# A change to a kernel

A Trainium2 kernel in Tile. Each change is traced through the code before it is run; then its result is given, and at the end why.

## The inputs

From the reference program:

~~~python
D_MODEL = 1024
BATCH = 1
SEQ = 512
DEPTH = 2
MEM_LEN = 256
N_MIXERS = 2
N_RET_LAYERS = (DEPTH + 1) // 2
N_CONV_LAYERS = DEPTH // 2
MIX_WIDTH = 2 * D_MODEL
XATTN_HEADS = 4
XATTN_WIDTH = MIX_WIDTH // 4
XATTN_HEAD_DIM = XATTN_WIDTH // XATTN_HEADS
BRANCH_WIDTH = MIX_WIDTH - XATTN_WIDTH
RET_HEADS = 8
RET_QK_DIM = D_MODEL // RET_HEADS
RET_V_DIM = BRANCH_WIDTH // RET_HEADS
CHUNK = 128
CONV_WIDTH = 31
ROPE_BASE = 10000.0
EPS = 1e-6
RET_IN_WIDTH = 2 * D_MODEL + BRANCH_WIDTH + XATTN_WIDTH + MIX_WIDTH
CONV_IN_WIDTH = 2 * BRANCH_WIDTH + XATTN_WIDTH + MIX_WIDTH
kernel_name = "hybrid_retention_conformer_memxattn"
_drawn_inputs = setup_inputs
def setup_inputs(seed: int = 0) -> dict:
    key = jax.random.key(seed)
    ks = jax.random.split(key, 20)
    f32 = jnp.float32
    nrm = lambda k, shape, scale: jax.random.normal(k, shape, f32) * scale
    x = jax.random.normal(ks[0], (BATCH, SEQ, D_MODEL), f32)
    mem = jax.random.normal(ks[1], (BATCH, MEM_LEN, D_MODEL), f32)
    offset = jax.random.randint(ks[2], (BATCH, 1), 0, 1024, dtype=jnp.int32)
    positions = offset + jnp.arange(SEQ, dtype=jnp.int32)[None, :]
    return {
        "x": x,
        "mem": mem,
        "positions": positions,
        "mem_norm_g": 1.0 + nrm(ks[3], (D_MODEL,), 0.02),
        "w_mem_kv": nrm(ks[4], (D_MODEL, 2 * XATTN_WIDTH), D_MODEL ** -0.5),
        "norm_pre_g": 1.0 + nrm(ks[5], (DEPTH, D_MODEL), 0.02),
        "norm_post_g": 1.0 + nrm(ks[6], (DEPTH, D_MODEL), 0.02),
        "ret_w_in": nrm(ks[7], (N_RET_LAYERS, D_MODEL, RET_IN_WIDTH), D_MODEL ** -0.5),
        "ret_w_out": nrm(ks[8], (N_RET_LAYERS, MIX_WIDTH, D_MODEL), MIX_WIDTH ** -0.5),
        "conv_w_in": nrm(ks[9], (N_CONV_LAYERS, D_MODEL, CONV_IN_WIDTH), D_MODEL ** -0.5),
        "conv_dw_w": nrm(ks[10], (N_CONV_LAYERS, CONV_WIDTH, BRANCH_WIDTH), CONV_WIDTH ** -0.5),
        "conv_dw_b": nrm(ks[11], (N_CONV_LAYERS, BRANCH_WIDTH), 0.02),
        "conv_ln_g": 1.0 + nrm(ks[12], (N_CONV_LAYERS, BRANCH_WIDTH), 0.02),
        "conv_ln_b": nrm(ks[13], (N_CONV_LAYERS, BRANCH_WIDTH), 0.02),
        "conv_w_out": nrm(ks[14], (N_CONV_LAYERS, MIX_WIDTH, D_MODEL), MIX_WIDTH ** -0.5),
    }
def setup_inputs(seed=0):
    import zlib
    import numpy as np
    out = dict(_drawn_inputs(seed))
    spreads = {}
    factors = {'mem_norm_g': 8.0,
     'norm_post_g': 2.702,
     'conv_ln_g': 27.524,
     'conv_ln_b': 27.15,
     'conv_dw_b': 3.322}
    for name, (base, spread) in spreads.items():
        noise = np.random.default_rng([zlib.crc32(name.encode()), seed]).standard_normal(out[name].shape)
        drawn = base * np.exp(spread * noise) if base else spread * noise
        out[name] = __import__('jax').numpy.asarray(drawn.astype(out[name].dtype))
    for name, factor in factors.items():
        out[name] = (out[name] * factor).astype(out[name].dtype)
    return out
~~~

## The kernel

This version passes the check below. Parts that the changes do not touch are left out, as marked.

~~~python
import math
from contextlib import ExitStack
import numpy as np
import concourse.bass as bass
import concourse.tile as tile
from concourse import mybir
from concourse._compat import with_exitstack
F32 = mybir.dt.float32
F32R = mybir.dt.float32r
I32 = mybir.dt.int32
AF = mybir.ActivationFunctionType
ALU = mybir.AluOpType
# ... lines 13 to 15 left out
P = 128
S = 512
NT = S // P
D = 1024
KD = D // P
M = 256
NH = 8
DK = 128
DV = 192
XH = 4
BW = 1536
NB = BW // P
CW = 31
EPS = 1e-6
SCALE = 1.0 / math.sqrt(128.0)
G = 512
# ... lines 32 to 37 stand in the diff
    return round(v / step) * step
PI1 = _bits(TWO_PI, 2.0**-12)
PI2 = _bits(TWO_PI - PI1, 2.0**-24)
# ... lines 41 to 63 left out
TA = _turns(22)
TB = _turns(12)
@with_exitstack
# ... lines 67 to 73 stand in the diff
    uid = [0]
    def nm(s):
        uid[0] += 1
        return f"{s}_{uid[0]}"
    def mm_ps():
        return ps.tile([P, 512], F32, tag="mm", bufs=4, name=nm("mm"))
    def tp_ps():
        return ps.tile([P, 512], F32, tag="tp", bufs=2, name=nm("tp"))
    def acc_ps():
        return ps.tile([P, 512], F32, tag="acc", bufs=2, name=nm("acc"))
    def big(dt, shape):
        return gp.tile(shape, dt, tag="big", bufs=8, name=nm("big"))
    def w4(shape=(P, D), dt=F32):
        return gp.tile(list(shape), dt, tag="w4", bufs=4, name=nm("w4"))
    def tiny(shape):
        return gp.tile(shape, F32, tag="tiny", bufs=32, name=nm("tiny"))
    ident = gp.tile([P, P], F32, name="ident")
    ones = gp.tile([P, P], F32, name="ones")
# ... lines 92 to 95 left out
    taps = gp.tile([P, NB, CW], F32, name="taps")
    cvec = gp.tile([P, 3, NB], F32, name="cvec")
    x1d = dp.tile([S, D], F32, name="x1d")
    nc.gpsimd.memset(nhalf, -0.5)
    nc.gpsimd.memset(ones, 1.0)
# ... lines 101 to 142 stand in the diff
        nc.tensor.matmul(dst, lh, rh, start=start, stop=False)
        nc.tensor.matmul(dst, lh, rl, start=False, stop=False)
        nc.tensor.matmul(dst, ll, rh, start=False, stop=stop)
    def proj(hT, tok_major, evac, n=S):
        cnt = n // P if tok_major else 4
        acc, unit = [], []
        def chunk(u, a):
            if not acc:
                acc.extend(mm_ps() for _ in range(cnt))
            if a == 0:
                unit[:] = next_unit()
            hi, lo = unit
            for k in range(2):
                kt = 2 * u + k
                hs = hT(kt)
                if tok_major:
                    lhs = tuple(t[:, a * P:(a + 1) * P] for t in hs)
                    split3(acc[a], lhs, (hi[:, k, :], lo[:, k, :]), kt == 0, kt == 7)
                else:
# ... lines 162 to 184 stand in the diff
                                op0=ALU.mult, op1=ALU.add)
        r = tiny([P, width])
        nc.gpsimd.tensor_tensor(out=r, in0=v, in1=nhalf[:, :width], op=ALU.pow)
        return r
    def spread(col, dg, sp):
        for t in range(NT):
            nc.vector.tensor_scalar(out=dg[:, t * P:(t + 1) * P], in0=ident,
                                    scalar1=col[:, t:t + 1], scalar2=None, op0=ALU.mult)
        nc.tensor.matmul(sp, ones, dg, start=True, stop=True)
        return sp
# ... lines 195 to 197 left out
        ss = tiny([P, 1])
        nc.scalar.activation(out=junk, in_=xt, func=AF.Square, accum_out=ss)
        return ss
    def transp(pt, xs, kp, ts_=(0, 1)):
# ... lines 202 to 223 left out
    def make_hT():
        h = [[big(F32R, [P, 4, S]) for _ in range(2)] for _ in range(2)]
        def dst(half):
# ... lines 227 to 230 left out
        return dst, get
    nc.scalar.dma_start(out=ident, in_=c_eye)
    nc.scalar.dma_start(out=gcols, in_=g_cols.rearrange("p (a k) -> p a k", a=3))
    mts = [w4() for _ in range(2)]
    for c in range(2):
# ... lines 236 to 247 stand in the diff
        nc.tensor.matmul(warm[:, :P], ones, ones, start=True, stop=True)
    memT = [big(F32R, [P, KD, M]) for _ in range(2)]
    mget = lambda kt: tuple(m[:, kt, :] for m in memT)
    mem_T = lambda kp: lambda: transpose_split(mts, kp, gcols[:, 0], mget)
    mr = {}
    def mem_rstd():
# ... lines 254 to 259 left out
    def mk_T(a):
        pt = tp_ps()
        for h in range(XH):
            nc.tensor.transpose(pt[:, h * P:(h + 1) * P], kks[a][:, h * P:(h + 1) * P], ident)
        nc.vector.tensor_copy(out=mkT[:, :, a * P:(a + 1) * P],
# ... lines 265 to 283 stand in the diff
            pe = pes[t] = w4([P, XH, M])
            mx = tiny([P, XH])
            sm = tiny([P, XH])
            for hp in range(2):
                sc = tp_ps()
# ... lines 289 to 320 left out
        def av(t):
# ... lines 322 to 326 left out
            tok = slice(t * P, (t + 1) * P)
            g = gx[:, :, tok]
            nc.vector.tensor_tensor(out=g, in0=po.rearrange("p (h n) -> p h n", h=XH), in1=g,
                                    op=ALU.mult)
# ... lines 331 to 342 stand in the diff
        return lambda a, acc: nc.scalar.activation(out=dst[:, a, :], in_=acc, func=AF.Silu)
    def out_proj(yT, layer, res, finish, junk, sides, mids=()):
        gpo = gp.tile([P, D], F32, tag="gb", bufs=1, name=nm("gpo"))
        nc.sync.dma_start(out=gpo, in_=bcast(post_g[layer], D))
        ss = [tiny([P, 2]) for _ in range(NT)]
        hold, acc, w = {}, [], []
        def mms(t, j, w):
            k = j % 2
            split3(acc[t], tuple(y[:, t * P:(t + 1) * P] for y in yT(j)),
                   (w[0][:, k, :], w[1][:, k, :]), j == 0, j == 15)
        def sumsq(t, half):
            nc.scalar.activation(out=junk(), in_=acc[t], func=AF.Square,
                                 accum_out=ss[t][:, half:half + 1])
        def lead(half, u, t):
# ... lines 357 to 360 left out
            for j in (2 * u, 2 * u + 1):
                mms(t, j, w)
            if u == 7:
                if "o0" not in hold:
                    wide = gp.tile([P, 3, NT, G], F32, tag="wide", bufs=1, name=nm("o0"))
                    hold["o0"] = wide[:, 0]
# ... lines 367 to 403 stand in the diff
        zeta = lp.tile([P, NH], F32, name="zeta")
        inv = lp.tile([P, 1], F32, name="inv")
        cosT = lp.tile([P, S], F32, name="cosT")
        sinT = lp.tile([P, S], F32, name="sinT")
# ... lines 408 to 416 left out
        def rope_tables():
# ... lines 418 to 455 left out
            for hf in range(2):
                src = slice(hf * 64, hf * 64 + 64)
# ... lines 458 to 460 left out
                nc.vector.tensor_copy(out=sinT[0:64, tok], in_=sn[src])
                ts(sinT[64:128, tok], sn[src], -1.0, 1.0, ALU.mult, ALU.mult)
        xq, gx = big(F32, [P, XH, S]), None
        yx = None
# ... lines 465 to 473 stand in the diff
        weave(proj(hT, False, evac_silu(gx)))
        yx = [big(F32R, [P, XH, S]) for _ in range(2)]
        xa = xattn(xq, gx, yx)
        weave(proj(hT, True, evac_vb(1)),
# ... lines 478 to 490 left out
        qk, mxs = {}, {}
        def evac_qk(g):
            def evac(a, acc):
# ... lines 494 to 509 stand in the diff
                sc = tp_ps()
                for c in range(NT):
                    cc = slice(c * P, (c + 1) * P)
                    nc.tensor.matmul(sc[:, cc], k[:, cc], q[:, cc], start=True, stop=True)
# ... lines 514 to 559 stand in the diff
                r = tiny([P, NT])
                nc.gpsimd.tensor_tensor(out=r, in0=var, in1=nhalf[:, :NT], op=ALU.pow)
# ... lines 562 to 572 stand in the diff
            def evac(t, acc):
                sg = w2("ra", 2)
                nc.scalar.activation(out=sg, in_=acc, func=AF.Silu)
                vv = vb[:, t, c * G:(c + 1) * G]
                nc.vector.tensor_tensor(out=vv, in0=vv, in1=sg, op=ALU.mult)
            return evac
        ym = {}
        def y_T(ct):
# ... lines 581 to 587 stand in the diff
                                        ident)
                split_y(ym[c], j, pt, nc.vector)
            return go
        weave(proj(hT, True, evac_gate(0)), head_sides(3))
# ... lines 592 to 599 stand in the diff
                nxt["dst"], nxt["get"] = make_hT()
            nc.sync.dma_start(out=x1d[t * P:(t + 1) * P, :], in_=y)
            nxt[t] = normed(y)
        def x1_T(kp):
# ... lines 604 to 610 stand in the diff
            return lp.tile(list(shape), F32, tag=tag, bufs=bufs, name=nm(tag))
        PR = 5
        PAD = CW - 1
        NOFFS = [[0, 0], [8, 8], [9, 9], [9, 9], [9, 9], [9, 9]]
        cy = gp.tile([P, NB, S], F32, tag="wide", bufs=1, name="cy")
        gls = {}
        def evac_ug(g):
            keep = {}
            def evac(a, acc):
                if a % 2 == 0:
                    keep["u"] = acc
                    return
                gl = lp.tile([P, PAD + S], F32, tag="gl", bufs=8, name=nm("gl"))
                nc.gpsimd.memset(gl[:, :PAD], 0.0)
                nc.scalar.activation(out=gl[:, PAD:], in_=acc, func=AF.Sigmoid)
                nc.vector.tensor_tensor(out=gl[:, PAD:], in0=keep["u"], in1=gl[:, PAD:],
# ... lines 627 to 663 stand in the diff
            for kp in range(4):
                transp(late["pt"][kp], [nxt[2], None], kp, (0,))
        def x1_T3():
# ... lines 667 to 793 stand in the diff
    n = g.shape[1] // G
    return g.reshape(k // 256, 2, P, n, G).transpose(3, 0, 2, 1, 4).reshape(n * (k // 256), P, 2 * G)
def _pairs(a, b, n):
    return [c for i in range(2 * n) for base in (a, b) for c in range(base + P * i, base + P * i + P)]
# ... lines 798 to 813 left out
    xi = np.broadcast_to(np.exp((idx[None, None, :] + 1) * GAMMA_LOG[None, :, None]), (P, NH, P))
# ... lines 815 to 845 left out
~~~

## The check

Each version is built for the chip and then run in the instruction-level simulator with its race detector on. The run must end, and the outputs must be finite and agree with the reference within bounds. A version can fail by a data race, a semaphore race, a deadlock, NaN or inf, wrong values, a read of memory that it has not written, or a refusal by the build. The simulator fills memory that was never written with NaN and refuses most reads of bytes that still belong to an earlier tile. Tile gives a tile its slot at its first write; tiles of one tag take their slots in the order in which the code first writes them, while other ready work may be reordered; a deadlock over slots is found when the kernel is built.

## Change 1, to the kernel above

~~~diff
--- before.py
+++ after.py
@@ -32,6 +32,8 @@
 GAMMA_LOG = np.log1p(-np.exp2(-5.0 - np.arange(NH, dtype=np.float64)))
 CHUNK_DECAY = [float(np.exp(P * g)) for g in GAMMA_LOG]
 WARM = 24
+RATE = (2.2, 2.2, 2.3, 2.3, 2.3, 2.3, 2.0, 2.0, 2.4, 2.4)
+LN = (6, 12, 14, 0, 3)
 MAGIC = 12582912.0
 TWO_PI = 2.0 * math.pi
 def _bits(v, step):
@@ -67,7 +69,9 @@
 def trunk(ctx, tc, x, mem, pos, g_cols, w_mem, post_g, w0, w1, dw_w, dw_b,
           ln_g, ln_b, c_mask, c_xi, c_zeta, c_inv, c_eye, out):
     nc = tc.nc
-    ctx.enter_context(tc.manual_schedule(engines={mybir.EngineType.PE}))
+    ET = mybir.EngineType
+    ctx.enter_context(tc.manual_schedule(
+        engines={ET.PE, ET.Activation, ET.DVE, ET.Pool, ET.SP}))
     gp = ctx.enter_context(tc.tile_pool(name="gp", bufs=1))
     ps = ctx.enter_context(tc.tile_pool(name="ps", bufs=1, space=PSUM))
     dp = ctx.enter_context(tc.tile_pool(name="dp", bufs=1, space=DRAM))
@@ -101,42 +105,62 @@
     units = [w_mem[i] for i in range(8)]
     units += [w0[i] for i in range(w0.shape[0])]
     units += [w1[i] for i in range(w1.shape[0])]
-    ready = {}
-    state = {"next": 0, "use": 0}
-    AHEAD = 3
-    def load_unit():
-        i = state["next"]
-        state["next"] += 1
-        with tc.high_priority(offset=300 if i >= 6 else 0):
-            raw = gp.tile([P, 2, G], F32, tag="wraw", bufs=3, name=nm("wraw"))
-            nc.sync.dma_start(out=raw, in_=units[i].rearrange("p (k c) -> p k c", k=2))
+    nu = len(units)
+    raws, his, los = {}, {}, {}
+    sent = {"dma": 0, "conv": 0, "use": 0}
+    held = []
+    def send(upto):
+        for i in range(sent["dma"], min(upto, sent["conv"] + 3, nu)):
+            raws[i] = gp.tile([P, 2, G], F32, tag="wraw", bufs=3, name=nm("wraw"))
+            nc.sync.dma_start(out=raws[i], in_=units[i].rearrange("p (k c) -> p k c", k=2))
+            sent["dma"] = i + 1
+    def conv_units(upto):
+        for i in range(sent["conv"], min(upto, nu)):
+            send(i + 1)
             hi = gp.tile([P, 2, G], F32R, tag="whi", bufs=5, name=nm("whi"))
             lo = gp.tile([P, 2, G], F32R, tag="wlo", bufs=5, name=nm("wlo"))
+            raw = raws.pop(i)
             nc.scalar.copy(out=hi, in_=raw)
-            if i < 8 or 56 <= i < 72 or i >= 118:
+            if i < 8 or 56 <= i < 72 or i in (73, 75, 119, 121) or i > 122:
                 nc.vector.tensor_tensor(out=lo, in0=raw, in1=hi.bitcast(F32), op=ALU.subtract)
             else:
-                cut = 256 if 71 < i < 78 else 512
                 for k in range(2):
-                    for c in range(0, G, cut):
-                        cs = (slice(None), k, slice(c, c + cut))
-                        nc.gpsimd.tensor_tensor(out=lo[cs], in0=raw[cs], in1=hi[cs].bitcast(F32),
-                                                op=ALU.subtract)
-        ready[i] = (hi, lo)
-    def next_unit():
-        while state["next"] <= state["use"] + AHEAD and state["next"] < len(units):
-            load_unit()
-        i = state["use"]
-        state["use"] += 1
-        return ready.pop(i)
-    def weave(chunks, sides=()):
+                    nc.gpsimd.tensor_tensor(out=lo[:, k], in0=raw[:, k],
+                                            in1=hi[:, k].bitcast(F32), op=ALU.subtract)
+            his[i], los[i] = hi, lo
+            sent["conv"] = i + 1
+    def prefetch():
+        n = sent["use"]
+        base = min(held) if held else n - 1
+        ahead = 0 if n < 8 else 3
+        conv_units(min(n + ahead, base + 5))
+        send(sent["conv"] + 3)
+    def next_unit(hold=False):
+        i = sent["use"]
+        sent["use"] += 1
+        if hold:
+            held.append(i)
+        conv_units(i + 1)
+        prefetch()
+        return his.pop(i), los.pop(i)
+    def release():
+        held.pop(0)
+        prefetch()
+    filler = []
+    def weave(chunks, sides=(), fill=0.0):
         at = {}
         for pos_, fn in sides:
             at.setdefault(pos_, []).append(fn)
+        due = 0.0
         for i, c in enumerate(chunks):
             c()
+            due += fill
             for fn in at.pop(i, ()):
                 fn()
+                due += fill
+            while due >= 1 and filler:
+                filler.pop(0)()
+                due -= 1
         assert not at, at
     def split3(dst, lhs, rhs, start, stop):
         (lh, ll), (rh, rl) = lhs, rhs
@@ -162,23 +186,41 @@
                     lhs = tuple(w[:, k, a * P:(a + 1) * P] for w in (hi, lo))
                     split3(acc[a][:, :n], lhs, hs, kt == 0, kt == 7)
             if u == 3:
-                with tc.high_priority(offset=400):
-                    evac(a, acc[a])
+                evac(a, acc[a])
         return [lambda u=u, a=a: chunk(u, a) for u in range(4) for a in range(cnt)]
-    def proj_halves(hT, evac):
+    def proj_halves(hT, evac, tok_major=False):
         acc, us = [], []
-        def chunk(f, a):
+        def chunk_tok(a, kh):
             if not acc:
                 acc.extend(mm_ps() for _ in range(4))
-                us.extend(next_unit() for _ in range(4))
+            for u in (2 * kh, 2 * kh + 1):
+                if len(us) <= u:
+                    us.append(next_unit(True))
+                for kt in (2 * u, 2 * u + 1):
+                    split3(acc[a], tuple(t[:, a * P:(a + 1) * P] for t in hT(kt)),
+                           tuple(w[:, kt % 2, :] for w in us[u]), kt == 0, kt == 7)
+                if a == 3:
+                    release()
+            if kh:
+                evac(a, acc[a])
+        if tok_major:
+            return [lambda a=a, kh=kh: chunk_tok(a, kh) for a0 in (0, 2) for kh in range(2)
+                    for a in (a0, a0 + 1)]
+        def chunk(f, u, a):
+            if not acc:
+                acc.extend(mm_ps() for _ in range(4))
+            if len(us) <= u:
+                us.append(next_unit(True))
             fs = slice(f * 256, (f + 1) * 256)
-            for kt in range(8):
-                w = tuple(w[:, kt % 2, a * P:(a + 1) * P] for w in us[kt // 2])
+            for kt in (2 * u, 2 * u + 1):
+                w = tuple(w[:, kt % 2, a * P:(a + 1) * P] for w in us[u])
                 split3(acc[a][:, fs], w, tuple(t[:, fs] for t in hT(kt)), kt == 0, kt == 7)
-            if f == 1:
-                with tc.high_priority(offset=400):
-                    evac(a, acc[a])
-        return [lambda f=f, a=a: chunk(f, a) for f in range(2) for a in range(4)]
+            if f == 1 and u == 3:
+                evac(a, acc[a])
+            if f == 1 and a == 3:
+                release()
+        return [lambda f=f, u=u, a=a: chunk(f, u, a)
+                for f in range(2) for u in range(4) for a in range(4)]
     def rstd_of(ss, n, width):
         v = tiny([P, width])
         nc.gpsimd.tensor_scalar(out=v, in0=ss, scalar1=1.0 / n, scalar2=EPS,
@@ -236,12 +278,13 @@
         for t in range(2):
             nc.sync.dma_start(out=mts[t][:, c * G:(c + 1) * G],
                               in_=mem[t * P:(t + 1) * P, c * G:(c + 1) * G])
-        load_unit()
+        send(c + 1)
+    send(3)
     xp = []
-    for half in range(2):
+    def x_load(half):
         xt = big(F32, [P, 2, D])
-        nc.scalar.dma_start(out=xt, in_=x[half * 256:(half + 1) * 256, :]
-                            .rearrange("(t p) d -> p t d", p=P))
+        nc.sync.dma_start(out=xt, in_=x[half * 256:(half + 1) * 256, :]
+                          .rearrange("(t p) d -> p t d", p=P))
         xp.append(xt)
     warm = mm_ps()
     for i in range(WARM):
@@ -265,19 +308,22 @@
                               in_=pt.rearrange("p (h n) -> p h n", h=XH))
     def evac_v(a, acc):
         nc.scalar.activation(out=mv[:, a, :], in_=acc, func=AF.Copy, scale=mr[a])
+    conv = lambda upto: lambda: (conv_units(upto), send(upto + 3))
     mem_T(0)()
+    conv_units(1)
     mem_T(1)()
     weave(proj(mget, True, evac_k, n=M),
-          [(1, mem_T(2)), (3, mem_T(3)), (4, mem_rstd)])
+          [(0, mem_T(2)), (0, conv(2)), (1, mem_T(3)), (2, lambda: x_load(0)), (2, conv(3)),
+           (3, mem_rstd), (4, conv(4)), (6, conv(5))])
     hdst, hT = make_hT()
     xs = {}
     def x_norm(half):
         xs[half] = [normed(xp[half][:, t, :]) for t in range(2)]
     x_T = lambda half, kp: lambda: transpose_split(xs[half], kp, gcols[:, 1], hdst(half))
-    x_norm(0)
     weave(proj(mget, True, evac_v, n=M),
-          [(1, lambda: mk_T(0)), (2, lambda: mk_T(1)), (3, lambda: x_norm(1)),
-           (4, x_T(0, 0)), (5, x_T(0, 1)), (6, x_T(0, 2)), (7, x_T(0, 3))])
+          [(0, conv(6)), (0, lambda: x_norm(0)), (1, lambda: mk_T(0)), (2, lambda: x_load(1)),
+           (2, conv(7)), (2, lambda: mk_T(1)), (4, conv(8)), (4, x_T(0, 0)), (5, x_T(0, 1)),
+           (6, conv(9)), (6, x_T(0, 2)), (7, x_T(0, 3)), (7, conv(10))])
     def xattn(xq, gx, yx):
         pes, pTs = {}, {}
         def scores(t):
@@ -331,12 +377,7 @@
             nc.scalar.copy(out=yx[0][:, :, tok], in_=g)
             nc.vector.tensor_tensor(out=yx[1][:, :, tok], in0=g,
                                     in1=yx[0][:, :, tok].bitcast(F32), op=ALU.subtract)
-        def hi(fn, t):
-            def go():
-                with tc.high_priority(offset=250):
-                    fn(t)
-            return go
-        return [(hi(scores, t), hi(p_T, t), hi(av, t)) for t in range(NT)]
+        return [tuple(lambda t=t, fn=fn: fn(t) for fn in (scores, p_T, av)) for t in range(NT)]
     def evac_copy(dst):
         return lambda a, acc: nc.scalar.copy(out=dst[:, a, :], in_=acc)
     def evac_silu(dst):
@@ -367,37 +408,38 @@
                     hold["xr"] = wide[:, 1:].rearrange("p a t c -> p (a t c)") \
                                             .rearrange("p (t d) -> p t d", t=NT)
                     nc.sync.dma_start(out=hold["xr"], in_=res.rearrange("(t p) d -> p t d", p=P))
-                with tc.high_priority(offset=300):
-                    sumsq(t, 0)
-                    nc.vector.tensor_tensor(out=hold["o0"][:, t, :], in0=acc[t], in1=gpo[:, :G],
-                                            op=ALU.mult)
+                sumsq(t, 0)
+                nc.vector.tensor_tensor(out=hold["o0"][:, t, :], in0=acc[t], in1=gpo[:, :G],
+                                        op=ALU.mult)
         def last(t, part):
-            if t == 0 and part == 0:
-                hold["w"] = [next_unit() for _ in range(4)]
+            if t == 0:
+                hold[part] = next_unit(True)
             for j in range(8 + 2 * part, 10 + 2 * part):
-                mms(t, j, hold["w"][part])
+                mms(t, j, hold[part])
+            if t == NT - 1:
+                release()
             if part < 3:
                 return
-            with tc.high_priority(offset=600):
-                sumsq(t, 1)
-                y = hold["xr"][:, t, :]
-                og = junk()
-                nc.vector.tensor_tensor(out=og, in0=acc[t], in1=gpo[:, G:], op=ALU.mult)
-                s1 = tiny([P, 1])
-                nc.vector.tensor_tensor(out=s1, in0=ss[t][:, 0:1], in1=ss[t][:, 1:2], op=ALU.add)
-                r = rstd_of(s1, D, 1)
-                for src, cs in ((hold["o0"][:, t, :], slice(0, G)), (og, slice(G, D))):
-                    nc.vector.scalar_tensor_tensor(out=y[:, cs], in0=src, scalar=r,
-                                                   in1=y[:, cs], op0=ALU.mult, op1=ALU.add)
-                finish(t, y)
+            sumsq(t, 1)
+            y = hold["xr"][:, t, :]
+            og = junk()
+            nc.vector.tensor_tensor(out=og, in0=acc[t], in1=gpo[:, G:], op=ALU.mult)
+            s1 = tiny([P, 1])
+            nc.vector.tensor_tensor(out=s1, in0=ss[t][:, 0:1], in1=ss[t][:, 1:2], op=ALU.add)
+            r = rstd_of(s1, D, 1)
+            for src, cs in ((hold["o0"][:, t, :], slice(0, G)), (og, slice(G, D))):
+                nc.vector.scalar_tensor_tensor(out=y[:, cs], in0=src, scalar=r,
+                                               in1=y[:, cs], op0=ALU.mult, op1=ALU.add)
+            finish(t, y)
         weave([lambda u=u, t=t: lead(0, u, t) for u in range(8) for t in range(NT)], sides)
         weave([lambda u=u, t=t: lead(1, u, t) for u in range(4) for t in range(NT)])
         weave([lambda t=t, p_=p_: last(t, p_) for t in range(NT) for p_ in range(4)], mids)
     def split_y(dst, j, src, lo_engine):
-        yh, yl = dst
-        nc.scalar.copy(out=yh[:, j, :], in_=src)
-        lo_engine.tensor_tensor(out=yl[:, j, :], in0=src, in1=yh[:, j, :].bitcast(F32),
-                                op=ALU.subtract)
+        yh, yl = dst[0][j], dst[1][j]
+        nc.scalar.copy(out=yh, in_=src)
+        lo_engine.tensor_tensor(out=yl, in0=src, in1=yh.bitcast(F32), op=ALU.subtract)
+    def y_pair():
+        return [[t[:, j, :] for j in range(4)] for t in (big(F32R, [P, 4, S]), big(F32R, [P, 4, S]))]
     with tc.tile_pool(name="l0", bufs=1) as lp:
         def w2(tag, bufs, shape=(P, S)):
             return lp.tile(list(shape), F32, tag=tag, bufs=bufs, name=nm(tag))
@@ -465,9 +507,8 @@
         vb = gp.tile([P, NT, BW], F32, tag="wide", bufs=1, name="vb")
         def evac_vb(c):
             return lambda t, acc: nc.scalar.copy(out=vb[:, t, c * G:(c + 1) * G], in_=acc)
-        for kp in range(4):
-            x_T(1, kp)()
-        weave(proj(hT, True, evac_vb(0)))
+        x_norm(1)
+        weave(proj_halves(hT, evac_vb(0), True), [(1 + kp, x_T(1, kp)) for kp in range(4)])
         rope_tables()
         weave(proj(hT, False, evac_copy(xq)))
         gx = big(F32, [P, XH, S])
@@ -494,16 +535,14 @@
                 qk[2 * g + a // 2, a % 2] = rope(acc, "qk"[a % 2])
             return evac
         def load_mx(g):
-            mx = mxs[g] = w2("mx", 1, [P, 2, 2, P])
+            mx = mxs[g] = w2("mx", 2, [P, 2, 2, P])
             for i, c in enumerate((c_mask, c_xi)):
                 nc.sync.dma_start(out=mx[:, i], in_=c[:, 2 * g * P:(2 * g + 2) * P]
                                   .rearrange("p (h n) -> p h n", h=2))
-        def head(h):
+        def head(h, at):
             vs = slice(h * DV, (h + 1) * DV)
             hold = {}
-            def first():
-                if h // 2 not in mxs:
-                    load_mx(h // 2)
+            def score():
                 mask, xi = (mxs[h // 2][:, i, h % 2, :].rearrange("p (o n) -> p o n", o=1)
                             for i in range(2))
                 q, k = qk[h, 0], qk[h, 1]
@@ -514,46 +553,52 @@
                 sT = hold["sT"] = w2("sT", 2, [P, NT, P])
                 nc.vector.tensor_tensor(out=sT, in0=sc.rearrange("p (c n) -> p c n", c=NT),
                                         in1=mask.broadcast_to([P, NT, P]), op=ALU.mult)
+                qx = hold["qx"] = w2("qx", 2, [P, 3, P])
+                nc.gpsimd.tensor_tensor(out=qx, in0=q[:, P:].rearrange("p (c n) -> p c n", c=3),
+                                        in1=xi.broadcast_to([P, 3, P]), op=ALU.mult)
+            def keys():
+                k = qk[h, 1]
                 kp = tp_ps()
                 for c in range(NT - 1):
                     cc = slice(c * P, (c + 1) * P)
                     nc.tensor.transpose(kp[:, cc], k[:, cc], ident)
-                kz = hold["kz"] = w2("kz", 1, [P, 3 * P])
+                kz = hold["kz"] = w2("kz", 2, [P, 3 * P])
                 nc.scalar.activation(out=kz, in_=kp[:, :3 * P], func=AF.Copy,
                                      scale=zeta[:, h:h + 1])
-                qx = hold["qx"] = w2("qx", 1, [P, 3, P])
-                nc.gpsimd.tensor_tensor(out=qx, in0=q[:, P:].rearrange("p (c n) -> p c n", c=3),
-                                        in1=xi.broadcast_to([P, 3, P]), op=ALU.mult)
-            def second():
-                st = hold["st"] = []
-                for c in range(NT - 1):
-                    if c % 2 == 0:
-                        up = tp_ps()
+            def state(cs):
+                st = hold.setdefault("st", [])
+                up = tp_ps()
+                for c in cs:
                     ud = up[:, (c % 2) * 256:(c % 2) * 256 + DV]
                     nc.tensor.matmul(ud, hold["kz"][:, c * P:(c + 1) * P], vb[:, c, vs],
                                      start=True, stop=True)
-                    s_ = lp.tile([P, DV], F32, tag="st", bufs=4, name=nm("st"))
+                for c in cs:
+                    ud = up[:, (c % 2) * 256:(c % 2) * 256 + DV]
+                    s_ = lp.tile([P, DV], F32, tag="st", bufs=5, name=nm("st"))
                     if c == 0:
                         nc.vector.tensor_copy(out=s_, in_=ud)
                     else:
                         nc.vector.scalar_tensor_tensor(out=s_, in0=st[-1], scalar=CHUNK_DECAY[h],
                                                        in1=ud, op0=ALU.mult, op1=ALU.add)
                     st.append(s_)
-            def third():
-                mvs = tiny([P, NT, 2])
-                ops = []
-                for c in range(NT):
-                    if c % 2 == 0:
-                        op = acc_ps()
+            def outs(cs):
+                if cs[0] == 0:
+                    hold["mvs"], hold["ops"] = tiny([P, NT, 2]), []
+                mvs, ops = hold["mvs"], hold["ops"]
+                op = acc_ps()
+                for c in cs:
                     od = op[:, (c % 2) * 256:(c % 2) * 256 + DV]
                     nc.tensor.matmul(od, hold["sT"][:, c, :], vb[:, c, vs], start=True, stop=c == 0)
                     if c:
                         nc.tensor.matmul(od, hold["qx"][:, c - 1, :], hold["st"][c - 1],
                                          start=False, stop=True)
+                    ops.append(od)
+                for c in cs:
                     bs = tiny([P, 6])
-                    nc.vector.bn_stats(out=bs, in_=od)
+                    nc.vector.bn_stats(out=bs, in_=ops[c])
                     nc.vector.bn_aggr(out=mvs[:, c, :], in_=bs)
-                    ops.append(od)
+                if cs[-1] < NT - 1:
+                    return
                 var = tiny([P, NT])
                 nc.gpsimd.tensor_scalar(out=var, in0=mvs[:, :, 1], scalar1=1.0, scalar2=EPS,
                                         op0=ALU.mult, op1=ALU.add)
@@ -562,11 +607,13 @@
                 for c in range(NT):
                     nc.vector.tensor_scalar(out=vb[:, c, vs], in0=ops[c], scalar1=mvs[:, c, 0:1],
                                             scalar2=r[:, c:c + 1], op0=ALU.subtract, op1=ALU.mult)
-            return first, second, third
+            parts = ((0, score), (1, keys), (3, lambda: state((0, 1))), (4, lambda: state((2,))),
+                     (5, lambda: outs((0, 1))), (6, lambda: outs((2, 3))))
+            return [(at + pos_, fn) for pos_, fn in parts]
         def head_sides(g):
-            h0, h1 = head(2 * g), head(2 * g + 1)
-            return [(4, h0[0]), (6, h0[1]), (8, h0[2]), (9, h1[0]), (11, h1[1]), (13, h1[2])]
-        weave(proj(hT, False, evac_qk(0)), [(2, xa[3][2])])
+            nxt_ = [(4, lambda: load_mx(g + 1))] if g < 3 else []
+            return nxt_ + head(2 * g, 1) + head(2 * g + 1, 8)
+        weave(proj(hT, False, evac_qk(0)), [(2, xa[3][2]), (8, lambda: load_mx(0))])
         for g in range(1, 4):
             weave(proj(hT, False, evac_qk(g)), head_sides(g - 1))
         def evac_gate(c):
@@ -581,7 +628,7 @@
             def go():
                 c, j = ct // 4, ct % 4
                 if j == 0:
-                    ym[c] = (big(F32R, [P, 4, S]), big(F32R, [P, 4, S]))
+                    ym[c] = y_pair()
                 pt = tp_ps()
                 for t in range(NT):
                     nc.tensor.transpose(pt[:, t * P:(t + 1) * P], vb[:, t, ct * P:(ct + 1) * P],
@@ -592,8 +639,9 @@
         weave(proj(hT, True, evac_gate(1)))
         weave(proj(hT, True, evac_gate(2)), [(4 + 3 * j, y_T(j)) for j in range(4)])
         def yT0(j):
-            src = yx if j < 4 else ym[(j - 4) // 4]
-            return tuple(s[:, j % 4, :] for s in src)
+            if j >= 4:
+                return tuple(s[j % 4] for s in ym[j // 4 - 1])
+            return tuple(s[:, j, :] for s in yx)
         nxt = {}
         def fin0(t, y):
             if t == 0:
@@ -604,7 +652,7 @@
             transpose_split([nxt[0], nxt[1]], kp, gcols[:, 2], nxt["dst"](0))
         out_proj(yT0, 0, x, fin0, lambda: w2("ra", 2),
                  [(2 * i, y_T(4 + i)) for i in range(8)],
-                 [(14, lambda: [x1_T(kp) for kp in range(4)])])
+                 [(12 + kp, lambda kp=kp: x1_T(kp)) for kp in range(4)])
         hT = nxt["get"]
     with tc.tile_pool(name="l1", bufs=1) as lp:
         def w2(tag, bufs, shape=(P, S)):
@@ -627,37 +675,46 @@
                                         op=ALU.mult)
                 gls[2 * g + a // 2] = gl
             return evac
+        parts, accs = {}, {}
+        def product(ct, k):
+            gl, tap = gls[ct], taps[:, ct, k:k + 1]
+            if k == 0:
+                parts[ct] = w2("part", 2)
+                nc.scalar.activation(out=parts[ct], in_=gl[:, k:k + S], func=AF.Identity,
+                                     scale=tap, bias=cvec[:, 0, ct:ct + 1])
+                return
+            pr = w2("pr", PR)
+            nc.scalar.activation(out=pr, in_=gl[:, k:k + S], func=AF.Copy, scale=tap)
+            nc.gpsimd.tensor_tensor(out=parts[ct], in0=parts[ct], in1=pr, op=ALU.add)
+        def tap_sum(ct, k, noff):
+            if k == noff:
+                accs[ct] = acc_ps()
+            gl, ac, tap = gls[ct], accs[ct], taps[:, ct, k:k + 1]
+            o = cy[:, ct, :] if k == CW - 1 else ac
+            if k == 0:
+                nc.vector.tensor_scalar(out=o, in0=gl[:, k:k + S], scalar1=tap,
+                                        scalar2=cvec[:, 0, ct:ct + 1], op0=ALU.mult, op1=ALU.add)
+                return
+            nc.vector.scalar_tensor_tensor(
+                out=o, in0=gl[:, k:k + S], scalar=tap,
+                in1=parts[ct] if k == noff else ac, op0=ALU.mult, op1=ALU.add)
+        def products(g):
+            return [lambda ct=2 * g + j, k=k: product(ct, k)
+                    for k in range(max(NOFFS[g])) for j in range(2) if k < NOFFS[g][j]]
+        def tap_sums(g):
+            return [lambda ct=2 * g + j, k=k: tap_sum(ct, k, NOFFS[g][j])
+                    for k in range(CW) for j in range(2) if k >= NOFFS[g][j]]
+        def merge(a, b, start=0.0):
+            out, m = [], 0
+            for i, f in enumerate(a):
+                out.append(f)
+                while m < len(b) and (i + 1) / len(a) >= start + (1 - start) * (m + 1) / len(b):
+                    out.append(b[m])
+                    m += 1
+            return out + b[m:]
         def conv(g):
-            pair = []
-            for j in range(2):
-                ct = 2 * g + j
-                gl = gls[ct]
-                noff = NOFFS[g][j]
-                bias = cvec[:, 0, ct:ct + 1]
-                part = w2("part", 3) if noff else None
-                for k in range(noff):
-                    tap = taps[:, ct, k:k + 1]
-                    if k == 0:
-                        nc.scalar.activation(out=part, in_=gl[:, k:k + S], func=AF.Identity,
-                                             scale=tap, bias=bias)
-                    else:
-                        pr = w2("pr", PR)
-                        nc.scalar.activation(out=pr, in_=gl[:, k:k + S], func=AF.Copy, scale=tap)
-                        nc.gpsimd.tensor_tensor(out=part, in0=part, in1=pr, op=ALU.add)
-                pair.append((ct, gl, part, noff, bias, acc_ps()))
-            for k in range(CW):
-                for ct, gl, part, noff, bias, ac in pair:
-                    if k < noff:
-                        continue
-                    o = cy[:, ct, :] if k == CW - 1 else ac
-                    tap = taps[:, ct, k:k + 1]
-                    if k == noff and not noff:
-                        nc.vector.tensor_scalar(out=o, in0=gl[:, k:k + S], scalar1=tap,
-                                                scalar2=bias, op0=ALU.mult, op1=ALU.add)
-                        continue
-                    nc.vector.scalar_tensor_tensor(
-                        out=o, in0=gl[:, k:k + S], scalar=tap,
-                        in1=part if k == noff else ac, op0=ALU.mult, op1=ALU.add)
+            nxt_ = products(g + 1) if g < 5 else []
+            filler.extend(merge(tap_sums(g), nxt_, 0.1))
         late = {}
         def x1_T2():
             late["pt"] = [tp_ps(), tp_ps(), acc_ps(), acc_ps()]
@@ -667,127 +724,155 @@
             for kp in range(4):
                 transp(late["pt"][kp], [None, nxt[3]], kp, (1,))
                 split_T(late["pt"][kp], kp, gcols[:, 2], nxt["dst"](1))
-        weave(proj_halves(hT, evac_ug(0)), [(1, x1_T2), (2, x1_T3)])
-        conv(0)
-        weave(proj(hT, False, evac_ug(1)))
-        conv(1)
-        weave(proj(hT, False, evac_ug(2)))
-        conv(2)
-        xq = big(F32, [P, XH, S])
-        weave(proj(hT, False, evac_copy(xq)))
-        weave(proj(hT, False, evac_ug(3)))
-        conv(3)
-        weave(proj(hT, False, evac_ug(4)))
-        conv(4)
-        gx = big(F32, [P, XH, S])
-        weave(proj(hT, False, evac_silu(gx)))
-        yx = [big(F32R, [P, XH, S]) for _ in range(2)]
-        xa = xattn(xq, gx, yx)
-        weave(proj(hT, False, evac_ug(5)),
-              [(1, xa[0][0]), (7, xa[0][1]), (9, xa[1][0]), (10, xa[0][2]), (15, xa[1][1])])
-        conv(5)
         NM = NB - 2
         ln = {}
-        def pair_sum(a, b):
-            o = w2("pr", PR)
-            nc.gpsimd.tensor_tensor(out=o, in0=a, in1=b, op=ALU.add)
-            return o
-        def m0_part(cp):
-            def go():
-                if cp == 0:
-                    ln["m0"] = tp_ps()
-                o = pair_sum(cy[:, 2 * cp, :], cy[:, 2 * cp + 1, :])
-                nc.tensor.matmul(ln["m0"], ones, o, start=cp == 0, stop=cp == NM // 2 - 1)
-                if cp == NM // 2 - 1:
-                    ln["m0s"] = w2("m0", 1)
-                    nc.scalar.mul(out=ln["m0s"], in_=ln["m0"], mul=1.0 / (NM * P))
-            return go
+        def gather(key, tile_):
+            if key not in ln:
+                ln[key] = tile_
+                return
+            if key + "s" not in ln:
+                ln[key + "s"] = w2("sum", 1)
+                nc.gpsimd.tensor_tensor(out=ln[key + "s"], in0=ln[key], in1=tile_, op=ALU.add)
+                return
+            nc.gpsimd.tensor_tensor(out=ln[key + "s"], in0=ln[key + "s"], in1=tile_, op=ALU.add)
+        def done(g):
+            for ct in (2 * g, 2 * g + 1):
+                gather("ysum", cy[:, ct, :])
         def shift(ct):
             z = cy[:, ct, :]
             nc.vector.tensor_tensor(out=z, in0=z, in1=ln["m0s"], op=ALU.subtract)
-        def square(ct, tag, bufs):
-            sq = w2(tag, bufs)
+        def square(ct):
+            sq = w2("pr", PR)
             nc.scalar.activation(out=sq, in_=cy[:, ct, :], func=AF.Square)
             return sq
-        def var_part(cp):
-            def go():
-                if cp == 0:
-                    ln["var"] = tp_ps()
-                shift(2 * cp)
-                shift(2 * cp + 1)
-                o = pair_sum(square(2 * cp, "part", 3), square(2 * cp + 1, "part", 3))
-                nc.tensor.matmul(ln["var"][0:1, :], ones[:, 0:1], o, start=cp == 0, stop=False)
-            return go
+        def m0_mean():
+            m0 = tp_ps()
+            nc.tensor.matmul(m0, ones, ln["ysums"], start=True, stop=True)
+            ln["m0s"] = w2("m0", 1)
+            nc.scalar.mul(out=ln["m0s"], in_=m0, mul=1.0 / (NM * P))
+            rest = filler[:]
+            del filler[:]
+            more = []
+            for ct in range(NM):
+                more.append(lambda ct=ct: shift(ct))
+                more.append(lambda ct=ct: gather("dsum", square(ct)))
+            filler.extend(merge(rest, more, 0.1) if rest else more)
+        def proj_conv(g):
+            return proj(hT, False, evac_ug(g))
+        R = RATE
+        weave(proj_halves(hT, evac_ug(0)), [(3, x1_T2), (12, x1_T3)])
+        filler.extend(tap_sums(0)[:20])
+        weave(proj_conv(1), fill=R[0])
+        while filler:
+            filler.pop(0)()
+        filler.extend(merge(tap_sums(0)[20:], products(1)))
+        filler.append(lambda: done(0))
+        weave(proj_conv(2), fill=R[1])
+        for g in range(1, 3):
+            filler.extend(merge(tap_sums(g), products(g + 1)))
+            filler.append(lambda g=g: done(g))
+        xq = big(F32, [P, XH, S])
+        weave(proj(hT, False, evac_copy(xq)), fill=R[2])
+        weave(proj_conv(3), fill=R[3])
+        weave(proj_conv(4), fill=R[4])
+        for g in range(3, 4):
+            filler.extend(merge(tap_sums(g), products(g + 1)))
+            filler.append(lambda g=g: done(g))
+        gx = big(F32, [P, XH, S])
+        weave(proj(hT, False, evac_silu(gx)), fill=R[5])
+        yx = [big(F32R, [P, XH, S]) for _ in range(2)]
+        xa = xattn(xq, gx, yx)
+        weave(proj_conv(5),
+              [(0, xa[0][0]), (3, xa[1][0]), (6, xa[0][1]), (9, xa[2][0]), (12, xa[1][1]),
+               (15, xa[0][2])], fill=R[6])
+        filler.extend(merge(tap_sums(4), products(5)))
+        filler.append(lambda: done(4))
+        filler.extend(tap_sums(5))
         gates = [None] * 3
-        def gate(c, sides):
-            gates[c] = big(F32, [P, 4, S])
-            weave(proj(hT, False, evac_silu(gates[c])), sides)
-        gate(0, [(1, xa[2][0]), (2, xa[1][2]), (7, xa[2][1]), (9, xa[3][0]), (10, xa[2][2]),
-                 (15, xa[3][1])])
-        gate(1, [(2, xa[3][2]), (4, m0_part(0)), (5, m0_part(1)), (6, m0_part(2)),
-                 (7, m0_part(3)), (11, m0_part(4))])
-        gate(2, [(1, var_part(0)), (4, var_part(1)), (7, var_part(2)), (10, var_part(3)),
-                 (13, var_part(4))])
+        def gate(c, sides, fill):
+            if c < 2:
+                g = big(F32, [P, 4, S])
+                gates[c] = [g[:, j, :] for j in range(4)]
+            else:
+                gates[c] = [lp.tile([P, PAD + S], F32, tag="gl", bufs=8, name=nm("g2"))[:, :S]
+                            for _ in range(4)]
+            weave(proj(hT, False, lambda a, acc: nc.scalar.activation(
+                out=gates[c][a], in_=acc, func=AF.Silu)), sides, fill)
+        def ln_ready():
+            while filler:
+                filler.pop(0)()
+            for ct in (NM, NM + 1):
+                shift(ct)
+            ln["d2"] = w2("pr", PR)
+            nc.vector.tensor_tensor(out=ln["d2"], in0=cy[:, NM, :], in1=cy[:, NM + 1, :],
+                                    op=ALU.add)
+            ln["sq"] = [ln["dsums"]] + [square(ct) for ct in (NM, NM + 1)]
         def ln_sums():
-            with tc.high_priority(offset=1500):
-                for ct in (NM, NM + 1):
-                    shift(ct)
-                el = ln["el"] = tp_ps()
-                for ct in (NM, NM + 1):
-                    nc.tensor.matmul(el, ones, cy[:, ct, :], start=ct == NM, stop=ct == NB - 1)
-                for ct in (NM, NM + 1):
-                    sq = square(ct, "part", 3)
-                    nc.tensor.matmul(ln["var"][0:1, :], ones[:, 0:1], sq, start=False,
-                                     stop=ct == NB - 1)
-                es = ln["es"] = w2("m0", 1)
-                nc.scalar.mul(out=es, in_=el, mul=1.0 / BW)
-                e2 = w2("pr", PR)
-                nc.vector.scalar_tensor_tensor(out=e2[0:1, :], in0=es[0:1, :], scalar=-float(BW),
-                                               in1=es[0:1, :], op0=ALU.mult, op1=ALU.mult)
-                vrow = ln["vrow"] = w2("pr", PR)
-                nc.vector.tensor_tensor(out=vrow[0:1, :], in0=ln["var"][0:1, :], in1=e2[0:1, :],
-                                        op=ALU.add)
-                for ct in range(NB):
-                    z = cy[:, ct, :]
-                    nc.vector.tensor_tensor(out=z, in0=z, in1=es, op=ALU.subtract)
+            el, vr = tp_ps(), tp_ps()
+            nc.tensor.matmul(el, ones, ln["d2"], start=True, stop=True)
+            for i, sq in enumerate(ln["sq"]):
+                nc.tensor.matmul(vr[0:1, :], ones[:, 0:1], sq, start=i == 0, stop=i == 2)
+            es = ln["es"] = w2("m0", 1)
+            nc.scalar.mul(out=es, in_=el, mul=1.0 / BW)
+            e2 = w2("pr", PR)
+            nc.vector.scalar_tensor_tensor(out=e2[0:1, :], in0=es[0:1, :], scalar=-float(BW),
+                                           in1=es[0:1, :], op0=ALU.mult, op1=ALU.mult)
+            vrow = ln["vrow"] = w2("pr", PR)
+            nc.vector.tensor_tensor(out=vrow[0:1, :], in0=vr[0:1, :], in1=e2[0:1, :], op=ALU.add)
+            for ct in range(3):
+                centre(ct)
+        def centre(ct):
+            z = cy[:, ct, :]
+            nc.vector.tensor_tensor(out=z, in0=z, in1=ln["es"], op=ALU.subtract)
         def ln_cols():
-            with tc.high_priority(offset=1500):
-                vcol = tp_ps()
-                for t in range(NT):
-                    nc.tensor.matmul(vcol[:, t:t + 1], ln["vrow"][0:1, t * P:(t + 1) * P],
-                                     ones[0:1, 0:1], start=True, stop=True)
-                vs_ = tiny([P, NT])
-                nc.vector.tensor_copy(out=vs_, in_=vcol[:, :NT])
-                ln["r"] = rstd_of(vs_, BW, NT)
+            vcol = tp_ps()
+            for t in range(NT):
+                nc.tensor.matmul(vcol[:, t:t + 1], ln["vrow"][0:1, t * P:(t + 1) * P],
+                                 ones[0:1, 0:1], start=True, stop=True)
+            vs_ = tiny([P, NT])
+            nc.vector.tensor_copy(out=vs_, in_=vcol[:, :NT])
+            ln["r"] = rstd_of(vs_, BW, NT)
+        def ln_spread():
+            ln["rb"] = spread(ln["r"], w2("pr", PR), acc_ps())
         ym = {}
-        def ln_out():
-            with tc.high_priority(offset=1500):
-                rb = spread(ln["r"], w2("pr", PR), acc_ps())
-                gm = {}
-                def finish_z(ct):
-                    c, j = ct // 4, ct % 4
-                    z = cy[:, ct, :]
-                    gm[ct] = nc.vector.tensor_tensor(out=z, in0=z, in1=gates[c][:, j, :],
-                                                     op=ALU.mult).ins
-                    if j == 0:
-                        ym[c] = (big(F32R, [P, 4, S]), big(F32R, [P, 4, S]))
-                    split_y(ym[c], j, z, nc.gpsimd)
-                for ct in range(NB):
-                    z = cy[:, ct, :]
-                    with tc.issue_after(gm[ct - 2]) if ct > 1 else ExitStack():
-                        nc.vector.tensor_tensor(out=z, in0=z, in1=rb, op=ALU.mult)
-                    nc.scalar.activation(out=z, in_=z, func=AF.Silu, scale=cvec[:, 1, ct:ct + 1],
-                                         bias=cvec[:, 2, ct:ct + 1])
-                    if ct:
-                        finish_z(ct - 1)
-                finish_z(NB - 1)
-        def yT1(j):
-            src = yx if j < 4 else ym[(j - 4) // 4]
-            return tuple(s[:, j % 4, :] for s in src)
+        def z_norm(ct):
+            z = cy[:, ct, :]
+            if ct > 2:
+                centre(ct)
+            nc.vector.tensor_tensor(out=z, in0=z, in1=ln["rb"], op=ALU.mult)
+            nc.scalar.activation(out=z, in_=z, func=AF.Silu, scale=cvec[:, 1, ct:ct + 1],
+                                 bias=cvec[:, 2, ct:ct + 1])
+        def z_gate(ct):
+            c, j = ct // 4, ct % 4
+            z = cy[:, ct, :]
+            nc.vector.tensor_tensor(out=z, in0=z, in1=gates[c][j], op=ALU.mult)
+            if ct in (0, 4):
+                ym[c] = y_pair()
+            if ct == 8:
+                lo = big(F32R, [P, 4, S])
+                ym[c] = [[], [lo[:, i, :] for i in range(4)]]
+            if ct >= 8:
+                ym[c][0].append(lp.tile([P, PAD + S], F32R, tag="gl", bufs=8,
+                                        name=nm("yh"))[:, :S])
+            split_y(ym[c], j, z, nc.gpsimd)
+        def z_step(ct):
+            if ct < NB:
+                z_norm(ct)
+            if ct:
+                z_gate(ct - 1)
+        gate(0, [(1, xa[3][0]), (4, xa[2][1]), (7, xa[1][2]), (9, xa[3][1]), (12, xa[2][2]),
+                 (15, xa[3][2])], R[7])
+        gate(1, [(LN[0], m0_mean)], R[8])
+        gate(2, [(LN[1], ln_ready), (LN[2], ln_sums)], R[9])
         def fin1(t, y):
             nc.sync.dma_start(out=out[t * P:(t + 1) * P, :], in_=y)
+        def yT1(j):
+            if j >= 4:
+                return tuple(s[j % 4] for s in ym[j // 4 - 1])
+            return tuple(s[:, j, :] for s in yx)
         out_proj(yT1, 1, x1d, fin1, lambda: w2("pr", PR),
-                 [(0, ln_sums), (3, ln_cols), (5, ln_out)])
+                 [(LN[3], ln_cols), (LN[4], ln_spread)]
+                 + [(LN[4] + (i + 1) // 2, lambda i=i: z_step(i)) for i in range(NB + 1)])
 def _units(w, cols):
     k = w.shape[0]
     g = np.ascontiguousarray(w[:, cols]) if cols is not None else w
~~~

### Trace

1. Hunks in order.
- Constants `RATE`, `LN`.
- `manual_schedule` widens from PE to all five engines, so every queue follows code order.
- Weight loader: `send`, `conv_units`, `prefetch`, `held`; tags `wraw` (3), `whi`/`wlo` (5); `weave` gains `filler`.
- `proj` loses priorities; `proj_halves` gains held units and a token-major form.
- x loads move into sides.
- `out_proj.last` holds units per part; `y_pair`.
- Layer 0: `x_norm(1)` moved, head split into parts, bufs of `mx`, `kz`, `qx`, `st` raised.
- Layer 1: conv as filler closures, `part` 3 to 2, new tag `sum` (1), `gather`, gate 2 and `yh` tiles on tag `gl` (8).

2. Weight slots. Does a raw or hi tile wait on a reader later in the same queue? `send` caps at `sent["conv"] + 3`, matching `wraw` bufs 3. `conv_units(min(n + ahead, base + 5))` with base n-1 converts up to unit n+2 while n-1 is in use: at most 4 live plus the one finished. With `held`, the cap is base+4, five slots. The explicit `conv(10)` runs at the last chunk of unit 7: units 7, 8, 9, 10 live. `last`: units held at t=0, released in order at `t == NT - 1`, each after its matmuls. The weight ring closes.

3. `proj_halves` PSUM flags. Feature-major: `acc[a][:, fs]` for f=0 finishes all kt before f=1 starts with `kt == 0`; the clear touches bits only, and f=0 data stays. `x1_T3` at position 12 precedes f=1 at position 16. Token-major order: (0,0),(1,0),(0,1),(1,1),(2,0),(3,0),...; tokens a=2 first read at chunk 4, but `x_T(1, kp)` sits at positions 1..4, so kp=3 follows chunk 4. Chunk 4 has kh=0, kt 0..3, needing kp 0 and 1 only; kp=3 is needed at chunk 6. Written in time.

4. Filler counts in layer 1. `tap_sums(0)`: 62; g=1: 46; g=2..5: 44. `products`: g=1: 16; others 18. `due` restarts per weave.
- conv1: 20 items, all drained. Queue then 42+16+1 = 59.
- conv2: 16×2.2 = 35.2, 35 popped, 24 left. Add 46+18+1 = 65 and 44+18+1 = 63: 152.
- xq: 36.8, 36 popped: 116.
- conv3: 36 popped; evacs at chunks 12..15.

5. Is `gls[6]` set before `products(3)` runs? It is set at chunk 13 of conv3, `gls[7]` at chunk 15. At conv3 start 116 remain, the last 63 being the g=2 block, so 53 precede it; 36 pops do not reach it. 80 left. conv4 pops 36: 44 left. No KeyError. Add 63 (g=3 with `products(4)`, `gls[8]`, `gls[9]` set): 107. gx pops 36: 71. conv5: (16+6)×2 = 44: 27 left. Add 63+44: 134.

6. Gate 0: (16+6)×2.0 = 44 pops: 90 left. Of these the last 44 are `tap_sums(5)`, so 46 remain up to and including `done(4)`.

7. Gate 1, `m0_mean` at position `LN[0]` = 6. Pops happen after the sides of a position, so chunks 0..5 give floor(6×2.4) = 14 pops before it (14.4). 76 remain; 32 items up to `done(4)` are still queued. The block for g=4 has 63 items, so 31 have run; tap k=30 for ct 8 and 9 has not been traced, nor `done(4)`.

8. What `m0_mean` reads: `matmul(m0, ones, ln["ysums"])`, then holding ct 0..7 only, divided by `NM * P`. Is a partial m0 harmful? The passing code takes `el` from tiles NM, NM+1 alone: `es = el / BW`, which is the residual mean only if shifted tiles 0..9 sum to zero, that is m0 is the exact mean of ten tiles. With eight tiles summed, m0 = S8/1280, the residual of tiles 0..9 is S(8,9), omitted from `es`. Mean error S(8,9)/1536: 256 channels of std σ give 16σ/1536, about 0.01σ, amplified by gain 27. Wrong values, if the build gets through.

9. The `sum` tag, bufs 1: `ysums` then `dsums`. `more` is merged with `rest` (76 items, start 0.1): item m of 20 goes after rest index with (i+1)/76 ≥ 0.1+0.045(m+1). `dsums` is first written at m=3 (second dsum gather): 0.28×76 = 21.3, after 22 rest items. `done(4)` is rest item 32. So Pool, in code order, holds `tensor_tensor(out=dsums)` ahead of `done(4)`'s `tensor_tensor(out=ysums, in0=ysums, ...)`. `dsums` needs the single slot, which is released only after all accessors of `ysums`, including that later Pool instruction. Pool's order is now fixed by `manual_schedule`. This is a cycle over slots, found at build.

10. Recheck of the counts, since the margin is what decides. The cycle needs `done(4)` after the m=3 insertion. Total items added after the drain: 59+65+63+63+63 = 313 through `done(4)`. Pops before `m0_mean`: 35+36+36+36+36+44+44+14 = 281. 313−281 = 32, agreeing with step 7. The rates are R[1]=2.2, R[2..5]=2.3, R[6]=R[7]=2.0, R[8]=2.4, as used. The margin is ten items beyond 22; rounding cannot close it.

11. A further `pr` check there: the first `square(0)` tile is held as `ln["dsum"]` until `dsums` is written, so later `pr` tiles would join the stall; same cycle.

12. Earlier slot cycles? `gl`, 8 slots: gl 8 (conv4 chunk 13) needs gl 0, whose taps finished in xq. gl 10 needs gl 2, finished in conv4. `acc`, 2 slots: `accs` for a pair live over long stretches while `av` allocates `po`; its tag is in lines left out. If `po` were `acc_ps`, a cycle would arise earlier, also a deadlock. `part` with 2 slots: parts of g+1 are first written at (i+1)/46 ≥ 1/18, after three taps, and parts of g are read by the first two. Closed.

13. `shift(8)` at m=16: 0.865×76, after rest item 66, later than the write of `cy[:, 8]` near item 30. No unwritten read.

14. Heads in layer 0: `outs((0,1))` and `outs((2,3))` take both `acc` slots, freed by the normalisation in the second call before the next head's position 13. `st` 3 per head in 5 slots; `mx` 2 slots, loaded one group ahead. `xa[3][2]` runs at position 2 of the first qk weave, before any head. `x_norm(0)` and `x_norm(1)` against `w4` slots depend on `normed`, left out.

15. Space: `mx` +2 KiB, `kz` and `qx` +1.5 KiB each, `st` +0.75 KiB in l0; l1 trades one `part` for `sum`. The total cannot be formed.

16. Weighing. The wrong mean of step 8 would show only after a run. The `sum` slot cycle of step 9 follows from the printed counts and the fixed Pool order and is met at build. The forecast is a deadlock; wrong values or a builder refusal are the lesser alternatives.

Verdict before the run: it deadlocks (chance of passing: 4 in 100).

### Result

The version deadlocked.

~~~text
DeadlockException: Deadlock detected!
Tile wraw_1024_5830 (needed by I-5831, InstDMACopy from kernel.py::115) is waiting for a slot of tag 'wraw' of pool 'gp' (bufs=3); all of that tag's slots are held by wraw_1003_5725, wraw_1009_5771, wraw_994_5670.
Tile sum_1013_5815 (needed by I-5816, InstTensorTensor from kernel.py::735) is waiting for a slot of tag 'sum' of pool 'l1' (bufs=1); all of that tag's slots are held by sum_773_4368.
Tile pr_1031_5885 (needed by I-5886, InstActivation from kernel.py::687) is waiting for a slot of tag 'pr' of pool 'l1' (bufs=5); all of that tag's slots are held by pr_1006_5764, pr_1012_5813, pr_1025_5846, pr_1026_5858, pr_1027_5868.
If the tiles on a line above must be live at the same time, raise bufs= for their tag or give some of them another tag.
  line 927, in kernel: with tile.TileContext(nc, schedule_with_timeline_sim=True) as tc:
~~~

## Trying a fix

Step 9 found this fault. `sum_1013_5815` is `dsums`, waiting at I-5816, line 735, for the single `sum` slot held by `sum_773_4368`, which is `ysums`; `done(4)` is still queued behind it. The `pr` and `wraw` lines are queues stalled behind that. `m0_mean` must first finish group 4.

~~~diff
--- before.py
+++ after.py
@@ -739,4 +739,5 @@
             for ct in (2 * g, 2 * g + 1):
                 gather("ysum", cy[:, ct, :])
+            ln["groups"] = g + 1
         def shift(ct):
             z = cy[:, ct, :]
@@ -747,4 +748,6 @@
             return sq
         def m0_mean():
+            while ln.get("groups", 0) < NM // 2:
+                filler.pop(0)()
             m0 = tp_ps()
             nc.tensor.matmul(m0, ones, ln["ysums"], start=True, stop=True)
~~~

The loop issues the 32 items through `done(4)`, so `ysums` covers ten tiles and its last reader, the `m0` matmul, precedes `dsums` in code. This also cures the mean of step 8. The 44 taps left merge with 20 items; 26 and 28 pops leave 10 for `ln_ready`. Later slots of `gl`, `big` and `pr` recount as free in time. Space totals and left-out lines remain the risk. Chance of passing: 80 in 100.

The patched version passed the check.

The patched version passed, in the simulator and not on a chip. The run confirms that issuing the queue through `done(4)` before the `m0` matmul removes the slot cycle, and that no second fault stands behind it. Both hunks act together, so neither was tested alone. This is a cure. It gives up the pacing of 32 filler items, which now come in one burst inside `gate(1, ...)`. The partial mean of step 8 never ran.

## Why change 1 failed

A tag with one slot can hold its next tile only after the last access to the present one. When one engine makes both that access and the first write of the next tile, and follows code order, the access must be traced before that write. The same holds when the access is on another engine but waits, through that engine's order or its data, on the later write. The rule rests on the build's slot accounting and on `manual_schedule`, which now covers Pool. Before the change neither `ysums` nor `dsums` existed: `m0_part` and `var_part` summed pairs into PSUM by matmul, and `conv(4)` was traced in full before `gate(1, ...)`.

On a chip. The build stops while the instructions are being ordered, so no program exists and nothing reaches a chip.

The trace in hindsight. Step 9 decided it, on the counts of steps 4 to 7 and 10, and these hold. Step 11's prediction about the `pr` tiles agrees with the message.

Step 9 assumed that `manual_schedule` fixes Pool's order, which no printed line defines; the deadlock agrees with it. Steps 12 (`po`) and 14 (`normed`) rested on left-out lines, and step 15 formed no total. The patched version leaves those lines unchanged and passes, so none of these doubts was a fault. Step 8's partial mean was never run, and the patched version does not have it.

To carry over. When work is deferred into a queue popped at a fixed rate and engine order follows code order, count the pops up to each point that consumes an accumulated tile. For a tag with N slots, check that the last accesses to the N tiles that hold them do not all wait, through an engine's order or its data, on the first write of the next tile on that tag. With one slot, on one engine in code order, the access must be traced first. Here N is 1.
